# Two transformer layers: gated FFNs around a three-branch token mixer

A Trainium2 kernel in Tile, and a series of changes to it. Each change is traced through the code, then its result is given.

The kernel runs two layers over 256 tokens of width 1024, each with a gated FFN, a mixer of three branches (dilated attention, sink attention, decay retention) and a second FFN, with a residual and a layer norm after each. Weights stream through `wst`, and ScalarE and VectorE split them into high and low parts, so that every product with a weight is three matmuls accumulated in the `acc` banks. Branch work is written as generators: `mm_unit` with `tick=True` calls `tick` after its half unit, and `tick` first steps `self.pairs` and that half's tasks and then may start one from the FIFO `self.waiting`. Scratch tiles share slots by tag, such as two `an`, one `af`, eight `slab`, two `va`, and in PSUM two `S`, one `U` and one `T`. Tile inserts the semaphores and gives a tile its slot at its first write.

## The inputs

The reference program's inputs, by name, type and shape:

~~~text
x: float32 [1, 256, 1024]
positions: int32 [1, 256]
w_in: float32 [2, 1024, 14336]
gate_bias: float32 [2, 3072]
attn_sinks: float32 [2, 16]
w_proj_a: float32 [2, 768, 1024]
w_proj_b: float32 [2, 1024, 1024]
w_proj_c: float32 [2, 1024, 1024]
w_out: float32 [2, 1024, 1024]
ffn1_up: float32 [2, 1024, 5632]
ffn1_down: float32 [2, 2816, 1024]
ffn2_up: float32 [2, 1024, 5632]
ffn2_down: float32 [2, 2816, 1024]
ln1_g: float32 [2, 1024]
ln1_b: float32 [2, 1024]
ln2_g: float32 [2, 1024]
ln2_b: float32 [2, 1024]
ln3_g: float32 [2, 1024]
ln3_b: float32 [2, 1024]
~~~

## The kernel

This version passes the check below.

~~~python
import math
from collections import deque
from contextlib import ExitStack
import numpy as np
import concourse.bass as bass
import concourse.tile as tile
from concourse import mybir
F32 = mybir.dt.float32
F32R = mybir.dt.float32r
BF16 = mybir.dt.bfloat16
I32 = mybir.dt.int32
AF = mybir.ActivationFunctionType
OP = mybir.AluOpType
PS = bass.MemoryType.PSUM
S, D, DEPTH, DFF = 256, 1024, 2, 2816
NA, HB, HC = 12, 16, 8
ALPHA = float(np.float32((2.0 * DEPTH) ** 0.25))
EPS = float(np.float32(1e-5))
NEG = -1e30
AW = 768
OFF_QB = 9 * AW
OFF_KB = OFF_QB + 1024
OFF_CQ = OFF_KB + 256
OFF_CK = OFF_CQ + 512
OFF_CV = OFF_CK + 512
OFF_CG = OFF_CV + 1024
OFF_G = OFF_CG + 1024
NEAR_ORDER = np.concatenate([np.arange(r, 128, 4) for r in range(4)])
HEAD_ORDER = np.array([16 * (n // 32) + n % 16 + 32 * (n % 32 // 16) for n in range(64)])
SWAP = [i ^ 16 for i in range(32)]
def up_cols(j):
    return np.concatenate([np.arange(256 * j, 256 * j + 256), DFF + np.arange(256 * j, 256 * j + 256)])
def a_cols(part, s):
    return part * AW + 256 * s + np.arange(256)
def roped(cols):
    return cols.reshape(-1, 64)[:, HEAD_ORDER].reshape(-1)
def mixer_chunks():
    out = []
    for n in range(2):
        out.append(("cv", n, OFF_CV + 512 * n + np.arange(512)))
    out.append(("cq", 0, roped(OFF_CQ + np.arange(512))))
    out.append(("ck", 0, roped(OFF_CK + np.arange(512))))
    for n in range(2):
        out.append(("bq", n, roped(OFF_QB + 512 * n + np.arange(512))))
    aqk = lambda s, g: out.append(("aqk", (s, g), np.concatenate([roped(a_cols(3 * g, s)), roped(a_cols(3 * g + 1, s))])))
    out.append(("bkv", 0, np.concatenate([roped(OFF_KB + np.arange(128)), OFF_KB + 128 + np.arange(128), a_cols(2, 0)])))
    for n in range(2):
        out.append(("cg", n, OFF_CG + 512 * n + np.arange(512)))
    for s in range(3):
        for g in range(3):
            aqk(s, g)
        if s == 1:
            out.append(("av0", 0, np.concatenate([a_cols(2, 1), a_cols(2, 2)])))
        out.append(("avf", s, np.concatenate([a_cols(5, s), a_cols(8, s)])))
    return out
def k_groups(kt):
    r = kt % 4
    return ([(0, r)] if r else []) + [(k, 4) for k in range(r, kt, 4)]
def plan():
    out = []
    std = lambda n: 512 * n + np.arange(512)
    def ffn(w):
        for j in range(11):
            out.append((w + "_up", "up", j, up_cols(j), 8))
        for n in range(2):
            out.append((w + "_down", "down", n, std(n), 22))
    ffn("ffn1")
    for kind, arg, cols in mixer_chunks():
        out.append(("w_in", kind, arg, cols, 8))
    gate = lambda b, n: out.append(("w_in", "gate", (b, n), OFF_G + 1024 * b + std(n), 8))
    proj = lambda b, n, w, kt: out.append((w, "proj", (b, n), std(n), kt))
    for n in range(2):
        proj(1, n, "w_proj_b", 8)
    for n in range(2):
        gate(1, n)
    for b, w, kt in ((2, "w_proj_c", 8), (0, "w_proj_a", 6)):
        for n in range(2):
            gate(b, n)
            proj(b, n, w, kt)
    for n in range(2):
        out.append(("w_out", "out", n, std(n), 8))
    ffn("ffn2")
    return out
def unit_order():
    p = plan()
    units = [(c, k, n) for c, (_, _, _, _, kt) in enumerate(p) for k, n in k_groups(kt)]
    return p, units
def masks():
    i = np.arange(256)
    near = 128 + NEAR_ORDER[:, None] - i
    far = np.arange(128)[:, None] % 64 - i[:64]
    d = i[128:, None] - i
    ok = [(near >= 0) & (near <= 128), far >= 0, (far >= 0) & (far % 4 == 0), (d >= 0) & (d <= 127)]
    return np.ascontiguousarray(np.where(np.concatenate(ok, axis=1), 0.0, NEG).astype(np.float32))
def decay():
    f = np.float32
    h = np.arange(HC, dtype=f)
    lg = np.log1p(-np.exp2(f(-5.0) - h))
    i = np.arange(256, dtype=f)
    rel = i[None, :] - np.arange(128, dtype=f)[:, None]
    t = np.exp(lg[:, None, None] * np.maximum(rel, f(0.0)))
    t = np.where(rel >= 0, t, f(0.0)) * f(0.125)
    return np.ascontiguousarray(t.transpose(1, 0, 2)).astype(f)
class Kernel:
    PREP = 3
    STAGE = 3
    SLABS = 8
    def __init__(self, ctx, tc, a):
        self.tc, self.nc, self.a = tc, tc.nc, a
        self.ctx = ctx
        pool = lambda n, **k: ctx.enter_context(tc.tile_pool(name=n, **k))
        self.per = pool("per", bufs=1)
        self.wst = pool("wst", bufs=self.STAGE)
        self.whl = pool("whl", bufs=4)
        self.sml = pool("sml", bufs=4)
        self.acc = pool("acc", bufs=4, space=PS)
        self.pt = pool("pt", bufs=1, space=PS)
        self.p1 = pool("p1", bufs=1, space=PS)
        self.tasks, self.fresh = [[], []], []
        self.pairs = []
        self.last = -3
        self.waiting = deque()
        self.now = 0
    def start(self, gen):
        self.fresh.append(gen)
    def queue(self, gen, kind):
        self.waiting.append((self.now + 2, gen, kind))
    def step(self, gens):
        alive = []
        for g in gens:
            try:
                next(g)
                alive.append(g)
            except StopIteration:
                pass
        return alive
    def tick(self, half):
        self.pairs = self.step(self.pairs)
        alive = self.step(self.tasks[half])
        kind = self.waiting and self.waiting[0][0] <= self.now and self.waiting[0][2]
        if kind and {"two": half == 1, "pair": self.now >= self.last + 3, "quad": not self.pairs}[kind]:
            g = self.waiting.popleft()[1]
            next(g)
            (alive if kind == "two" else self.pairs).append(g)
            self.last = self.now
        self.tasks[half] = alive + self.fresh
        self.fresh = []
        self.now += 1
    def busy(self):
        return self.waiting or self.fresh or self.pairs or self.tasks[0] or self.tasks[1]
    def drain(self):
        while self.busy():
            self.tick(0)
            self.tick(1)
    def build_units(self):
        self.chunks, self.units = [], []
        off = 0
        for l in range(DEPTH):
            p, us = unit_order()
            base = len(self.chunks)
            for c, (w, kind, arg, cols, kt) in enumerate(p):
                self.chunks.append(dict(layer=l, gemm=w, kind=kind, arg=arg, kt=kt, left=[0, 0], ps=[None, None],
                                        idx=c))
            for c, k, n in us:
                self.units.append((base + c, k, n, off))
                off += 128 * n * 512
        for c, k, n, _ in self.units:
            self.chunks[c]["left"][0] += 1
            self.chunks[c]["left"][1] += 1
        self.dma_next = 0
        self.hi_next = self.lo_next = 0
        self.staged, self.ready = {}, {}
    def dma_until(self, u):
        while self.dma_next <= min(u, len(self.units) - 1):
            _, _, n, off = self.units[self.dma_next]
            t = self.wst.tile([128, 4, 512], F32, name="ws")
            w = self.a["w"]
            src = bass.AP(tensor=w.tensor, offset=w.offset + off, ap=[[n * 512, 128], [1, n * 512]])
            self.nc.sync.dma_start(t[:, :n].rearrange("p k n -> p (k n)"), src)
            self.staged[self.dma_next] = t
            self.dma_next += 1
    def dma_early(self, v, k):
        _, _, n, off = self.units[v]
        if k == 0:
            self.staged[v] = self.wst.tile([128, 4, 512], F32, name="ws")
            self.ready[v] = tuple(self.whl.tile([128, 4, 512], F32R, name=x) for x in ("wh", "wl"))
            self.dma_next = self.hi_next = self.lo_next = v + 1
        w = self.a["w"]
        self.nc.sync.dma_start(self.staged[v][:, k], bass.AP(tensor=w.tensor, offset=w.offset + off + 512 * k,
                                                             ap=[[n * 512, 128], [1, 512]]))
    def split_early(self, v, ks):
        for k in ks:
            self.split(*(x[:, k] for x in self.ready[v]), self.staged[v][:, k])
        if k == 3:
            self.dma_until(v + self.STAGE)
    def hi_until(self, u):
        while self.hi_next <= min(u, len(self.units) - 1):
            v = self.hi_next
            n = self.units[v][2]
            self.dma_until(v)
            wh = self.whl.tile([128, 4, 512], F32R, name="wh")
            wl = self.whl.tile([128, 4, 512], F32R, name="wl")
            self.ready[v] = (wh, wl)
            self.nc.scalar.activation(wh[:, :n], self.staged[v][:, :n], AF.Copy)
            self.hi_next += 1
    def lo_until(self, u):
        self.hi_until(u)
        while self.lo_next <= min(u, len(self.units) - 1):
            v = self.lo_next
            n = self.units[v][2]
            ws = self.staged.pop(v)
            wh, wl = self.ready[v]
            self.nc.vector.tensor_tensor(wl[:, :n], ws[:, :n], wh[:, :n].bitcast(F32), op=OP.subtract)
            self.lo_next += 1
            self.dma_until(v + self.STAGE)
    def mm_unit(self, u, t, mid=None, tick=False):
        nc = self.nc
        c, k0, n, _ = self.units[u]
        ch = self.chunks[c]
        if ch["ps"][t] is None:
            ch["ps"][t] = self.acc.tile([128, 512], F32, name="acc")
        ps = ch["ps"][t]
        wh, wl = self.ready[u]
        if k0 == 0 and t == 0:
            if ch["kind"] == "avf" and ch["arg"] == 2:
                assert self.b_done == 4
                self.queue_yT(1, 8)
            elif ch["kind"] == "gate" and ch["arg"] == (2, 0):
                self.queue_yT(2, 8)
            elif ch["kind"] == "gate" and ch["arg"] == (0, 0):
                self.drain()
                self.queue_yT(0, 6)
        ch["left"][t] -= 1
        parts = self.parts(ch, t)
        for i, (c0, c1, f) in enumerate(parts):
            for k in range(n):
                if mid and k == n // 2:
                    mid()
                pairs = f(k0 + k, wh[:, k], wl[:, k])
                for j, (a, b) in enumerate(pairs):
                    first = k0 + k == 0 and i == 0 and j == 0
                    last = ch["left"][t] == 0 and k == n - 1 and j == 2
                    nc.tensor.matmul(ps[:, c0:c1], a, b, start=first, stop=last, skip_group_check=len(parts) > 1)
        if tick:
            self.tick(t)
        if ch["left"][t] == 0:
            getattr(self, "done_" + ch["kind"])(ch, t, ps)
            ch["ps"][t] = None
    def parts(self, ch, t):
        kind = ch["kind"]
        def pairs(k):
            if kind == "down":
                return self.hT[0][:, k], self.hT[1][:, k]
            if kind in ("proj", "out"):
                hi, lo = (self.mT if kind == "out" else self.yT[ch["arg"][0]])[k // 4]
                return hi[:, k % 4], lo[:, k % 4]
            return self.xT[0][:, k], self.xT[1][:, k]
        def tokens(i, order, c0=0, c1=512):
            def f(k, wh, wl):
                h, l = (order(v, i) for v in pairs(k))
                return (l, wh[:, c0:c1]), (h, wl[:, c0:c1]), (h, wh[:, c0:c1])
            return f
        def channels(b):
            def f(k, wh, wl):
                h, l = pairs(k)
                c = slice(128 * b, 128 * b + 128)
                return (wl[:, c], h), (wh[:, c], l), (wh[:, c], h)
            return f
        nat = lambda v, i: v[:, 128 * i:128 * i + 128]
        if kind in ("cq", "ck", "bq", "aqk", "gate", "proj") or kind == "up" and ch["arg"] > 1 or kind == "bkv" and t == 0:
            return [(256 * b, 256 * b + 256, channels(2 * t + b)) for b in range(2)]
        if kind == "bkv":
            return [(256 * i, 256 * i + 256, tokens(i, nat, 256)) for i in range(2)]
        return [(0, 512, tokens(t, nat))]
    def setup(self):
        nc, a = self.nc, self.a
        self.x = [self.per.tile([128, 1024], F32, name=f"x{t}") for t in range(2)]
        self.ident = self.per.tile([128, 128], F32, name="ident")
        load = lambda t, n: nc.sync.dma_start(self.x[t][:, 512 * n:512 * n + 512],
                                              a["x"][128 * t:128 * t + 128, 512 * n:512 * n + 512])
        nc.scalar.dma_start(self.ident, a["ident"])
        load(0, 0)
        self.dma_early(0, 0)
        load(0, 1)
        for k in range(1, 4):
            self.dma_early(0, k)
        load(1, 0)
        load(1, 1)
        for v in (1, 2):
            for k in range(4):
                self.dma_early(v, k)
        self.dma_until(self.STAGE - 1)
        self.xT = [self.per.tile([128, 8, 256], F32R, name=f"xT{i}") for i in range(2)]
        self.mask = self.per.tile([128, 640], F32, name="mask")
        self.sink = self.per.tile([128, DEPTH, HB], F32, name="sink")
        self.nhalf = self.per.tile([128, 4], F32, name="nhalf")
        nc.vector.memset(self.nhalf, -0.5)
        self.cos = self.per.tile([128, 256], F32, name="cos")
        self.sin = self.per.tile([128, 256], F32, name="sin")
        self.gbias = self.per.tile([128, DEPTH, 3, 8], F32, name="gbias")
        self.st = [self.per.tile([128, 2, 6], F32, name=f"st{t}") for t in range(2)]
    def warm_up(self, n):
        if n == 6:
            self.zero = self.fp.tile([128, 512], BF16, name="zero")
            self.nc.vector.memset(self.zero, 0.0)
            self.warm = self.p1.tile([128, 512], F32, name="S", bufs=2)
        for _ in range(n):
            self.nc.tensor.matmul(self.warm, self.zero[:, :128], self.zero, start=True, stop=True)
    def late_setup(self):
        nc, a, p = self.nc, self.a, self.fp
        sk, ps = a["attn_sinks"], a["pos"]
        pos = p.tile([128, 256], I32, name="pos")
        freq = p.tile([128, 2], F32, name="freq")
        for _ in range(4):
            yield
        q = nc.sync
        q.dma_start(pos, bass.AP(tensor=ps.tensor, offset=ps.offset, ap=[[0, 128], [1, 256]]))
        q.dma_start(freq, a["freq"])
        q.dma_start(self.gbias.rearrange("p l b n -> p (l b n)"), a["gate_bias"])
        q.dma_start(self.sink, bass.AP(tensor=sk.tensor, offset=sk.offset, ap=[[0, 128], [HB, DEPTH], [1, HB]]))
        q.dma_start(self.mask, a["mask"])
        for _ in range(6):
            yield
        ang = p.tile([128, 256], F32, name="ang")
        n = p.tile([128, 256], F32, name="n")
        nc.vector.tensor_copy(n, pos)
        nc.vector.tensor_scalar(ang, n, freq[:, 0:1], None, op0=OP.mult)
        yield
        nc.vector.tensor_scalar(n, ang, float(1.0 / (2.0 * math.pi)), None, op0=OP.mult)
        nc.vector.tensor_scalar(n, n, 12582912.0, None, op0=OP.add)
        nc.vector.tensor_scalar(n, n, 12582912.0, None, op0=OP.subtract)
        yield
        rest = 2.0 * math.pi
        for bits in (7, 7, 7, 24):
            u = 2.0 ** (math.floor(math.log2(rest)) - bits + 1)
            part = round(rest / u) * u if bits == 24 else math.floor(rest / u) * u
            rest -= part
            nc.vector.scalar_tensor_tensor(ang, n, -float(part), ang, op0=OP.mult, op1=OP.add)
        yield
        lim = 3.1415925
        nc.vector.tensor_scalar(ang, ang, lim, -lim, op0=OP.min, op1=OP.max)
        nc.scalar.activation(self.sin, ang, AF.Sin, scale=freq[:, 1:2])
        nc.vector.tensor_scalar(n, ang, -1.0, None, op0=OP.mult)
        nc.vector.tensor_tensor(ang, ang, n, op=OP.max)
        yield
        nc.vector.tensor_scalar(ang, ang, -1.0, math.pi / 2.0, op0=OP.mult, op1=OP.add)
        nc.scalar.activation(self.cos, ang, AF.Sin)
        yield
    def load_gain(self, queue, which, l, tiles):
        self.g, self.b = tiles
        for t, n in ((self.g, "g"), (self.b, "b")):
            v = self.a[f"ln{which}_{n}"]
            queue.dma_start(t, bass.AP(tensor=v.tensor, offset=v.offset + l * D, ap=[[0, 128], [1, D]]))
    def split(self, hi, lo, ps):
        self.nc.scalar.activation(hi, ps, AF.Copy)
        self.nc.vector.tensor_tensor(lo, ps, hi.bitcast(F32), op=OP.subtract)
    def x_transposes(self, t, js=(0, 1)):
        nc = self.nc
        for j in js:
            pool, tag, n = ((self.pt, "T", 1), (self.p1, "S", 2))[j]
            ps = pool.tile([128, 4, 128], F32, name=tag, bufs=n)
            for k in range(4):
                c = 512 * j + 128 * k
                nc.tensor.transpose(ps[:, k], self.x[t][:, c:c + 128], self.ident)
            sl = lambda v: v[:, 4 * j:4 * j + 4, 128 * t:128 * t + 128]
            self.split(sl(self.xT[0]), sl(self.xT[1]), ps)
    def residual(self, t, n, ps, scale):
        nc = self.nc
        xs = self.x[t][:, 512 * n:512 * n + 512]
        nc.vector.scalar_tensor_tensor(xs, xs, scale, ps, op0=OP.mult, op1=OP.add)
        nc.vector.bn_stats(self.st[t][:, n], xs)
    def norm(self, t, eps):
        nc = self.nc
        mv = self.sml.tile([128, 2], F32, name="mv")
        nc.vector.bn_aggr(mv, self.st[t])
        rs = self.sml.tile([128, 1], F32, name="rs")
        nc.vector.tensor_scalar(rs, mv[:, 1:2], eps, None, op0=OP.add)
        nc.gpsimd.tensor_tensor(rs, rs, self.nhalf[:, 0:1], op=OP.pow)
        for n in range(2):
            sl = slice(512 * n, 512 * n + 512)
            xs = self.x[t][:, sl]
            nc.vector.scalar_tensor_tensor(xs, xs, mv[:, 0:1], self.g[:, sl], op0=OP.subtract, op1=OP.mult)
            nc.vector.scalar_tensor_tensor(xs, xs, rs, self.b[:, sl], op0=OP.mult, op1=OP.add)
    def done_up(self, ch, t, ps):
        nc, j = self.nc, ch["arg"]
        if j > 1:
            if t == 0:
                self.sa = self.fp.tile([128, 512], F32, name="sa", bufs=2)
                nc.scalar.activation(self.sa, ps, AF.Silu)
                return
            h = self.fp.tile([128, 2, 256], F32, name="h", bufs=2)
            nc.vector.tensor_tensor(h, self.sa, ps, op=OP.mult)
            self.split(self.hT[0][:, 2 * j:2 * j + 2], self.hT[1][:, 2 * j:2 * j + 2], h)
            return
        sa = self.fp.tile([128, 512], F32, name="sa", bufs=2)[:, :256]
        nc.scalar.activation(sa, ps[:, :256], AF.Silu)
        if t == 0:
            self.h = self.fp.tile([128, 2, 256], F32, name="h", bufs=2)
        nc.vector.tensor_tensor(self.h[:, t], sa, ps[:, 256:], op=OP.mult)
        if t == 1:
            self.start(self.h_transposes(j, self.h))
    def h_transposes(self, j, h):
        nc = self.nc
        ps = self.pt.tile([128, 2, 256], F32, name="T")
        for b in range(2):
            for t in range(2):
                nc.tensor.transpose(ps[:, b, 128 * t:128 * t + 128], h[:, t, 128 * b:128 * b + 128], self.ident)
        self.split(self.hT[0][:, 2 * j:2 * j + 2], self.hT[1][:, 2 * j:2 * j + 2], ps)
        yield
    def done_down(self, ch, t, ps):
        n = ch["arg"]
        self.residual(t, n, ps, 2.0 * ALPHA)
        if n == 1:
            self.norm(t, 4.0 * EPS)
    def rope(self, dst, ps):
        nc = self.nc
        n = ps.shape[1]
        t1, t2 = (self.mp.tile([128, 2, 256], F32, name="rt", bufs=3)[:, :n] for _ in range(2))
        trig = lambda v: v[:, None, :].to_broadcast([128, n, 256])
        nc.vector.stream_shuffle(t2, ps, SWAP)
        nc.vector.tensor_tensor(t1, ps, trig(self.cos), op=OP.mult)
        nc.vector.tensor_tensor(t2, t2, trig(self.sin), op=OP.mult)
        dst(t1, t2)
    def roped(self, half, ps, slab, order="nat"):
        dst = slab[:, 2 * half:2 * half + 2]
        ps = ps.rearrange("p (b t) -> p b t", b=2)
        def add(t1, t2):
            if order == "nat":
                self.nc.vector.tensor_tensor(dst, t1, t2, op=OP.add)
                return
            for b in range(2):
                if order == "quad":
                    v = lambda x: x[:, b].rearrange("p (a c) -> p c a", c=4)
                    d = dst[:, b].rearrange("p (c a) -> p c a", c=4)
                else:
                    v = lambda x: x[:, b].rearrange("p (t a c) -> p t c a", t=2, c=4)
                    d = dst[:, b].rearrange("p (t c a) -> p t c a", t=2, c=4)
                self.nc.vector.tensor_tensor(d, v(t1), v(t2), op=OP.add)
        self.rope(add, ps)
    def new_slab(self):
        return self.mp.tile([128, 4, 256], F32, name="slab", bufs=self.SLABS)
    def new_y(self, form="p (t c) -> p t c", n=2):
        d = dict(zip("bt" if n == 8 else "tc", (n, 2048 // n)))
        return self.mp.tile([128, 2048], F32, name="y", bufs=3).rearrange(form, **d)
    def done_aqk(self, ch, t, ps):
        s, g = ch["arg"]
        if t == 0:
            self.aqk[s, g] = self.new_slab()
        self.roped(t, ps, self.aqk[s, g], "quad" if g else "nat" if t else "near")
    def done_av0(self, ch, t, ps):
        if t == 0:
            self.vn = self.mp.tile([128, 2, 2, 256], F32, name="vn")
        self.nc.scalar.activation(self.vn[:, :, t], ps.rearrange("p (s c) -> p s c", s=2), AF.Copy)
    def done_avf(self, ch, t, ps):
        nc, s = self.nc, ch["arg"]
        if t == 0:
            self.vf[s] = self.mp.tile([128, 4, 256], F32, name="va", bufs=2)
            self.stage = self.new_slab().rearrange("p (t g) c -> p t g c", t=2)
        nc.scalar.activation(self.stage[:, t], ps.rearrange("p (g c) -> p g c", g=2), AF.Copy)
        for r in range(4):
            for g in range(2):
                p0 = 64 * g + 32 * t
                nc.gpsimd.dma_start(self.vf[s][p0:p0 + 32, r], self.stage[r::4, t, g])
        if t == 1:
            self.queue(self.a_quad(s), "quad")
    def done_bkv(self, ch, t, ps):
        nc = self.nc
        if t == 1:
            self.y[0] = self.new_y("p (b t) -> p b t", 8)
            nc.scalar.activation(self.y[0][:, 6:8], ps.rearrange("p (t c) -> p t c", t=2), AF.Copy)
            for n in range(2):
                for b in range(4):
                    self.queue(self.b_pair(n, b), "pair")
            return
        self.kb = self.mp.tile([128, 2, 256], F32, name="kb")
        self.vb = self.mp.tile([128, 2, 128], F32, name="vb")
        def add(t1, t2):
            for n in range(2):
                r = slice(64 * n, 64 * n + 64)
                for e in range(2):
                    nc.vector.tensor_tensor(self.kb[64 * e:64 * e + 64, n], t1[r, 0], t2[r, 0], op=OP.add)
        self.rope(add, ps[:, None, :256])
        vT = self.mp.tile([128, 512], F32, name="rt", bufs=3)
        nc.scalar.activation(vT[:, :256], ps[:, 256:], AF.Copy)
        self.start(self.vb_task(vT))
    def vb_task(self, vT):
        nc = self.nc
        ps = self.pt.tile([128, 2, 128], F32, name="T")
        for t in range(2):
            nc.tensor.transpose(ps[:, t], vT[:, 128 * t:128 * t + 128], self.ident)
        nc.scalar.activation(self.vb, ps, AF.Copy)
        yield
    def probs(self, spare=False):
        p = self.far_probs() if spare else self.mp.tile([128, 768], F32, name="an", bufs=2)
        return p[:, :768].rearrange("p (e k) -> p e k", e=2)
    def far_probs(self):
        return self.mp.tile([128, 1024], F32, name="af")
    def two_S(self):
        return [self.p1.tile([128, 512], F32, name="S", bufs=2) for _ in range(2)]
    def transpose_p(self, P, lo, hi, spare=False):
        nc = self.nc
        ps = self.p1.tile([128, 512], F32, name="S", bufs=2) if spare else self.pt.tile([128, 512], F32, name="T")
        for i in range(lo, hi):
            nc.tensor.transpose(ps[:, 128 * (i - lo):128 * (i - lo) + 128], P[:, 128 * i:128 * i + 128], self.ident)
        nc.scalar.activation(P[:, 128 * lo:128 * hi], ps[:, :128 * (hi - lo)], AF.Copy)
    def pair_scores(self, q, k):
        Sp = self.two_S()
        for t in range(2):
            for e in range(2):
                r = slice(64 * e, 64 * e + 64)
                self.nc.tensor.matmul(Sp[e][:, 128 * t:128 + 256 * t], q[r, 128 * t:128 * t + 128],
                                      k[r, :128 * t + 128], start=True, stop=True)
        return Sp
    def masked(self, P, Sp, mask, mx):
        self.nc.vector.tensor_tensor_reduce(out=P, in0=Sp, in1=mask, op0=OP.add, op1=OP.max, scale=1.0, scalar=-3e38,
                                            accum_out=mx)
    def exp(self, P, nm, den):
        self.nc.scalar.activation(P, P, AF.Exp, bias=nm, scale=0.125, accum_out=den)
    TILES = (slice(0, 128), slice(128, 384))
    def near_scores(self, s, b, stat):
        nc = self.nc
        k = self.aqk[s, 0]
        Sp = self.pair_scores(k[:, b], k[:, 2 + b])
        P = self.probs()
        mx = self.sml.tile([128, 2, 2], F32, name="mx")
        for e in range(2):
            for t in range(2):
                self.masked(P[:, e, self.TILES[t]], Sp[e][:, self.TILES[t]], self.mask[:, 128 - 128 * t:256], mx[:, t, e:e + 1])
        nc.vector.tensor_scalar(stat[:, 0, :, 2 * b:2 * b + 2], mx, -0.125, None, op0=OP.mult)
        for e in range(2):
            h = 2 * b + e
            for t in range(2):
                self.exp(P[:, e, self.TILES[t]], stat[:, 0, t, h:h + 1], stat[:, 1, t, h:h + 1])
        return P
    def far_scores(self, s, stat):
        nc = self.nc
        Sp = self.two_S()
        for b in range(2):
            for rp in range(2):
                for g in range(2):
                    k = self.aqk[s, g + 1]
                    c0 = 256 * b + 128 * rp + 64 * g
                    for e in range(2):
                        for c in range(2):
                            r = slice(64 * e, 64 * e + 64)
                            tq = slice(64 * (2 * rp + c), 64 * (2 * rp + c) + 64)
                            nc.tensor.matmul(Sp[e][64 * c:64 * c + 64, c0:c0 + 64], k[r, b, tq], k[r, 2 + b, tq],
                                             start=True, stop=True)
        P = self.far_probs()
        mx = self.sml.tile([128, 2, 4], F32, name="fx")
        for b in range(2):
            for e in range(2):
                h = 2 * b + e
                for rp in range(2):
                    c0 = 256 * b + 128 * rp
                    self.masked(P[:, 256 * h + 128 * rp:256 * h + 128 * rp + 128], Sp[e][:, c0:c0 + 128],
                                self.mask[:, 256:384], mx[:, rp, h:h + 1])
        nc.vector.tensor_scalar(stat[:, 0], mx, -0.125, None, op0=OP.mult)
        for h in range(4):
            for rp in range(2):
                self.exp(P[:, 256 * h + 128 * rp:256 * h + 128 * rp + 128], stat[:, 0, rp, h:h + 1], stat[:, 1, rp, h:h + 1])
        return P
    def a_quad(self, s):
        nc = self.nc
        new = lambda n: self.sml.tile([128, 2, 2, 4], F32, name=n, bufs=2)
        near, far, moved, f, w = (new(n) for n in ("near", "far", "moved", "af", "aw"))
        places = [(slice(32 * r, 32 * r + 32), t, slice(64 * (r % 2) + 32 * t, 64 * (r % 2) + 32 * t + 32), r // 2)
                  for r in range(4) for t in range(2)]
        P = []
        for b in range(2):
            P.append(self.near_scores(s, b, near))
            yield
            yield
        for rows, t, to, rp in places:
            nc.gpsimd.tensor_copy(moved[to, :, rp], near[rows, :, t])
        F = self.far_scores(s, far)
        yield
        top = self.sml.tile([128, 2, 4], F32, name="top", bufs=2)
        nc.vector.tensor_tensor(top, moved[:, 0], far[:, 0], op=OP.min)
        for g, x in enumerate((moved, far)):
            nc.vector.tensor_tensor(f[:, g], top, x[:, 0], op=OP.subtract)
        nc.scalar.activation(f, f, AF.Exp)
        for g, x in enumerate((moved, far)):
            nc.vector.tensor_tensor(w[:, g], f[:, g], x[:, 1], op=OP.mult)
        nc.vector.tensor_tensor(top, w[:, 0], w[:, 1], op=OP.add)
        nc.vector.reciprocal(top, top)
        for g in range(2):
            nc.vector.tensor_tensor(f[:, g], f[:, g], top, op=OP.mult)
        fn = self.sml.tile([128, 2, 4], F32, name="fn", bufs=2)
        for rows, t, to, rp in places:
            nc.scalar.activation(fn[rows, t], f[to, 0, rp], AF.Copy)
        yield
        for b in range(2):
            for e in range(2):
                for t in range(2):
                    sl = P[b][:, e, self.TILES[t]]
                    nc.scalar.activation(sl, sl, AF.Copy, scale=fn[:, t, 2 * b + e:2 * b + e + 1])
        for h in range(4):
            for rp in range(2):
                sl = F[:, 256 * h + 128 * rp:256 * h + 128 * rp + 128]
                nc.scalar.activation(sl, sl, AF.Copy, scale=f[:, 1, rp, h:h + 1])
        yield
        for x, n in ((P[0], 6), (P[1], 6), (F, 8)):
            x = x.rearrange("p e k -> p (e k)") if n == 6 else x
            self.transpose_p(x, 0, 4)
            self.transpose_p(x, 4, n, spare=True)
            yield
        yield
        self.a_values(s, P, F)
    def a_values(self, s, P, F):
        nc = self.nc
        U = self.p1.tile([128, 2, 256], F32, name="U")
        near = self.y[0][:, 6:8] if s == 0 else self.vn[:, s - 1]
        mm = lambda out, v, p, first, last: nc.tensor.matmul(out, v, p, start=first, stop=last, skip_group_check=True)
        for b in range(2):
            head = lambda e: (U[64 * e:64 * e + 64, b], slice(64 * (2 * b + e), 64 * (2 * b + e) + 64), P[b][:, e],
                              F[:, 256 * (2 * b + e):256 * (2 * b + e) + 256])
            for e in range(2):
                u, v, p, _ = head(e)
                mm(u.rearrange("p (r t a) -> p t r a", r=4, t=2), near[:, 0, v], p[:, 0:256], True, False)
            for e in range(2):
                u, v, p, _ = head(e)
                mm(u.rearrange("p (r t a) -> p t r a", r=4, t=2)[:, 1], near[:, 1, v], p[:, 256:384], False, False)
            for r in range(4):
                for e in range(2):
                    u, v, _, p = head(e)
                    mm(u[:, 64 * r:64 * r + 64], self.vf[s][:, r, v], p[:, 64 * r:64 * r + 64], False, r == 3)
        nc.scalar.activation(self.y[0][:, 2 * s:2 * s + 2].rearrange("p b (a r) -> p b r a", r=4),
                             U.rearrange("p b (r a) -> p b r a", r=4), AF.Copy)
    def done_bq(self, ch, t, ps):
        n = ch["arg"]
        if t == 0:
            self.bq[n] = self.new_slab()
            if n == 0:
                self.y[1] = self.new_y("p (b t) -> p b t", 8)
        self.roped(t, ps, self.bq[n])
    def b_pair(self, n, b):
        nc, l = self.nc, self.layer
        Sp = self.pair_scores(self.bq[n][:, b], self.kb[:, n])
        P = self.b_p[n, b] = self.probs((4 * n + b) % 3 == 2)
        mx, nm, den, es = (self.sml.tile([128, 2, 2], F32, name=x) for x in ("bmx", "bnm", "bden", "bes"))
        h = 8 * n + 2 * b
        for e in range(2):
            sk = self.sink[:, l, h + e:h + e + 1]
            for t in range(2):
                self.masked(P[:, e, self.TILES[t]], Sp[e][:, self.TILES[t]], self.mask[:, 512 - 128 * t:640], mx[:, e, t:t + 1])
            nc.vector.tensor_scalar(mx[:, e], mx[:, e], 0.125, sk, op0=OP.mult, op1=OP.max)
        nc.vector.tensor_scalar(nm, mx, -1.0, None, op0=OP.mult)
        for e in range(2):
            sk = self.sink[:, l, h + e:h + e + 1]
            for t in range(2):
                self.exp(P[:, e, self.TILES[t]], nm[:, e, t:t + 1], den[:, e, t:t + 1])
            nc.scalar.activation(es[:, e], mx[:, e], AF.Exp, bias=sk, scale=-1.0)
        yield
        nc.vector.tensor_tensor(den, den, es, op=OP.add)
        nc.vector.reciprocal(den, den)
        for e in range(2):
            for t in range(2):
                sl = P[:, e, self.TILES[t]]
                nc.scalar.activation(sl, sl, AF.Copy, scale=den[:, e, t:t + 1])
        yield
        x = P.rearrange("p e k -> p (e k)")
        self.transpose_p(x, 0, 4)
        yield
        self.transpose_p(x, 4, 6)
        if b % 2 == 0:
            return
        yield
        U = self.p1.tile([128, 2, 256], F32, name="U")
        v = self.vb[:, :, 64 * n:64 * n + 64]
        for i in range(2):
            p = self.b_p[n, b - 1 + i]
            for j in range(2):
                for e in range(2):
                    u = U[64 * e:64 * e + 64, i]
                    nc.tensor.matmul(u[:, 128 * j:], v[:, j], p[:, e, 256 * j:256 + 128 * j], start=j == 0, stop=j == 1,
                                     skip_group_check=True)
        nc.scalar.activation(self.y[1][:, 4 * n + b - 1:4 * n + b + 1], U, AF.Copy)
        self.b_done += 1
    def done_cq(self, ch, t, ps):
        if t == 0:
            self.cqk = [self.new_slab(), None]
        self.roped(t, ps, self.cqk[0])
    def done_ck(self, ch, t, ps):
        if t == 0:
            self.cqk[1] = self.new_slab()
        self.roped(t, ps, self.cqk[1])
        if t == 1:
            for p in range(HC // 2):
                self.queue(self.c_pair(p), "two")
            self.dec = []
            for i in range(2):
                d = self.new_slab()
                self.nc.gpsimd.dma_start(d, self.a["decay"][:, 4 * i:4 * i + 4])
                self.dec.append(d)
    def done_cg(self, ch, t, ps):
        nc, n = self.nc, ch["arg"]
        assert self.c_done >= 4 * n + 4
        z = self.mp.tile([128, 512], F32, name="rt", bufs=3)
        nc.scalar.activation(z, ps, AF.Silu)
        y = self.y[2][:, t, 512 * n:512 * n + 512]
        nc.vector.tensor_tensor(y, y, z, op=OP.mult)
    def done_cv(self, ch, t, ps):
        n = ch["arg"]
        if n == 0 and t == 0:
            self.y[2] = self.new_y()
        if t == 0:
            self.cv[n] = self.mp.tile([128, 4, 256], F32, name="va", bufs=2).rearrange("p (t a) c -> p t (a c)", t=2)
        self.nc.scalar.activation(self.cv[n][:, t], ps, AF.Copy)
    def c_pair(self, p):
        nc = self.nc
        Sp = self.two_S()
        Q, K = ([x[64 * e:64 * e + 64, p] for e in range(2)] for x in self.cqk)
        for e in range(2):
            nc.tensor.matmul(Sp[e][:, 0:256], K[e][:, 0:128], Q[e], start=True, stop=True)
        for e in range(2):
            nc.tensor.matmul(Sp[e][:, 256:384], K[e][:, 128:256], Q[e][:, 128:256], start=True, stop=True)
        A = self.probs(p == 2)
        for e in range(2):
            h = 2 * p + e
            dec = self.dec[h // 4][:, h % 4]
            nc.vector.tensor_tensor(A[:, e, 0:256], Sp[e][:, 0:256], dec, op=OP.mult)
            nc.vector.tensor_tensor(A[:, e, 256:384], Sp[e][:, 256:384], dec[:, 0:128], op=OP.mult)
        yield
        yield
        U = self.p1.tile([128, 2, 2, 128], F32, name="U")
        for e in range(2):
            h = 2 * p + e
            v = self.cv[h // 4][:, :, 128 * (h % 4):128 * (h % 4) + 128]
            nc.tensor.matmul(U[:, 0, e], A[:, e, 0:128], v[:, 0], start=True, stop=True)
            nc.tensor.matmul(U[:, 1, e], A[:, e, 128:256], v[:, 0], start=True, stop=False)
            nc.tensor.matmul(U[:, 1, e], A[:, e, 256:384], v[:, 1], start=False, stop=True)
        st = self.sml.tile([128, 4, 6], F32, name="cst", bufs=2)
        mv = self.sml.tile([128, 4, 2], F32, name="cmv", bufs=2)
        r = self.y[2].rearrange("p t (h d) -> p t h d", d=128)[:, :, 2 * p:2 * p + 2]
        nc.scalar.activation(r, U, AF.Copy)
        yield
        for i in range(4):
            nc.vector.bn_stats(st[:, i], r[:, i // 2, i % 2])
            nc.vector.bn_aggr(mv[:, i], st[:, i:i + 1])
        rs = self.sml.tile([128, 4], F32, name="crs", bufs=2)
        nc.vector.tensor_scalar(rs, mv[:, :, 1], EPS, None, op0=OP.add)
        nc.gpsimd.tensor_tensor(rs, rs, self.nhalf, op=OP.pow)
        yield
        for i in range(4):
            nc.vector.tensor_scalar(r[:, i // 2, i % 2], r[:, i // 2, i % 2], mv[:, i, 0:1], rs[:, i:i + 1],
                                    op0=OP.subtract, op1=OP.mult)
        self.c_done = 2 * p + 2
        yield
    def pair(self):
        return tuple(self.mp.tile([128, 4, 256], F32R, name="slab", bufs=self.SLABS) for _ in range(2))
    def queue_yT(self, br, nb):
        self.yT[br] = {}
        for half in range(2):
            self.tasks[half].append(self.yT_task(br, range(2 * half, nb, 4)))
    def yT_task(self, br, blocks):
        nc = self.nc
        for b in blocks:
            if b // 4 not in self.yT[br]:
                self.yT[br][b // 4] = self.pair()
            if br == 2:
                ps = self.pt.tile([128, 2, 256], F32, name="T")
                for i in range(2):
                    for t in range(2):
                        nc.tensor.transpose(ps[:, i, 128 * t:128 * t + 128],
                                            self.y[br][:, t, 128 * (b + i):128 * (b + i) + 128], self.ident)
            else:
                ps = self.y[br][:, b:b + 2]
            hi, lo = self.yT[br][b // 4]
            self.split(hi[:, b % 4:b % 4 + 2], lo[:, b % 4:b % 4 + 2], ps)
            yield
    def done_gate(self, ch, t, ps):
        nc, (br, n) = self.nc, ch["arg"]
        g = self.mp.tile([128, 512], F32, name="rt", bufs=3)
        self.gate[n, t] = g
        for i in range(2):
            sl = slice(256 * i, 256 * i + 256)
            b = 4 * n + 2 * t + i
            nc.scalar.activation(g[:, sl], ps[:, sl], AF.Sigmoid, bias=self.gbias[:, ch["layer"], br, b:b + 1])
        if br == 1:
            m = self.m[:, 2 * n + t]
            nc.vector.tensor_tensor(m, m, g, op=OP.mult)
    def done_proj(self, ch, t, ps):
        nc, (br, n) = self.nc, ch["arg"]
        if br == 1 and n == 0 and t == 0:
            self.m = self.mp.tile([128, 2048], F32, name="y", bufs=3).rearrange("p (n c) -> p n c", n=4)
        m = self.m[:, 2 * n + t]
        if br == 1:
            nc.scalar.activation(m, ps, AF.Copy)
            return
        g = self.gate[n, t]
        nc.vector.tensor_tensor(g, ps, g, op=OP.mult)
        nc.vector.tensor_tensor(m, m, g, op=OP.add)
        if br == 0:
            if t == 0:
                self.mT.append(self.pair())
            hi, lo = self.mT[n]
            self.split(hi[:, 2 * t:2 * t + 2], lo[:, 2 * t:2 * t + 2], m.rearrange("p (b t) -> p b t", b=2))
            if n == 1 and t == 1:
                self.load_gain(self.nc.gpsimd, 2, ch["layer"], [self.mp.tile([128, 1024], F32, name="slab", bufs=self.SLABS)
                                                for _ in range(2)])
    def done_out(self, ch, t, ps):
        n = ch["arg"]
        self.residual(t, n, ps, ALPHA)
        if n == 1:
            self.norm(t, EPS)
    def open_phase(self, kind, l):
        es = ExitStack()
        if kind == "ffn":
            self.fp = es.enter_context(self.tc.tile_pool(name="ffn", bufs=1, reuse_waits="tile"))
            self.hT = [self.fp.tile([128, 22, 256], F32R, name=f"hT{i}") for i in range(2)]
        else:
            self.mp = es.enter_context(self.tc.tile_pool(name="mix", bufs=1, reuse_waits="tile"))
            self.layer = l
            self.aqk, self.vf, self.y, self.bq = {}, {}, {}, {}
            self.b_p, self.cv, self.yT, self.gate = {}, {}, {}, {}
            self.b_done = 0
            self.mT = []
        return es
    def run(self):
        self.build_units()
        self.setup()
        W = 3
        which = {"ffn1": 1, "mix": 2, "ffn2": 3}
        phases = []
        for u, (c, _, _, _) in enumerate(self.units):
            ph = (self.chunks[c]["layer"], self.phase_name(c))
            if not phases or phases[-1][0] != ph:
                phases.append([ph, u, u])
            phases[-1][2] = u + 1
        for i, ((l, name), s, e) in enumerate(phases):
            es = self.open_phase("mix" if name == "mix" else "ffn", l)
            if i == 0:
                first = s + 1
                self.warm_up(6)
                for j in range(2):
                    self.x_transposes(0, (j,))
                    if j == 0:
                        self.warm_up(3)
                    self.split_early(0, (2 * j, 2 * j + 1))
                self.mm_unit(0, 0, lambda: (self.x_transposes(1), self.split_early(1, range(4))))
                self.mm_unit(0, 1)
                self.split_early(2, range(4))
                self.lo_until(W)
                self.start(self.late_setup())
            else:
                first = s + W
                for u in (s, s + 1):
                    self.mm_unit(u, 0)
                self.mm_unit(s + 2, 0, lambda: (self.x_transposes(1), self.hi_until(s + W)))
                self.lo_until(s + W)
                for j in range(W):
                    self.mm_unit(s + j, 1, tick=True)
                    self.lo_until(s + W + j)
                    self.hi_until(s + W + j + 1)
            for u in range(first, e - W):
                if u == s + 8 and name != "mix":
                    self.load_gain(self.nc.sync, which[name], l, [self.fp.tile([128, 1024], F32, name=f"gain{j}") for j in range(2)])
                self.mm_unit(u, 0, tick=True)
                self.hi_until(u + 3)
                self.mm_unit(u, 1, tick=True)
                self.lo_until(u + 3)
            self.drain()
            for u in range(e - W, e):
                self.mm_unit(u, 0)
                if u == e - 2:
                    self.lo_until(e)
            for j in range(W):
                if j == W - 1:
                    self.lo_until(e + 1)
                    if i + 1 < len(phases):
                        self.x_transposes(0)
                    self.lo_until(e + 2)
                self.mm_unit(e - W + j, 1)
            es.close()
        for t in range(2):
            for n in range(2):
                sl = slice(512 * n, 512 * n + 512)
                self.nc.sync.dma_start(self.a["out"][0, 128 * t:128 * t + 128, sl], self.x[t][:, sl])
    def phase_name(self, c):
        g = self.chunks[c]["gemm"]
        return g[:4] if g.startswith("ffn") else "mix"
def build(tc, a):
    with ExitStack() as ctx:
        k = Kernel(ctx, tc, a)
        ctx.enter_context(tc.manual_schedule())
        k.run()
def host_arrays(inputs):
    f = np.float32
    get = lambda n: np.asarray(inputs[n])
    w = []
    for l in range(DEPTH):
        p, us = unit_order()
        mats = {g: get({"ffn1_up": "ffn1_up", "ffn1_down": "ffn1_down"}.get(g, g))[l] for g in {c[0] for c in p}}
        for c, k, n in us:
            g, _, _, cols, _ = p[c]
            u = mats[g][128 * k:128 * (k + n)][:, cols]
            w.append(np.ascontiguousarray(u.reshape(n, 128, 512).transpose(1, 0, 2)).reshape(-1))
    pos = get("positions").astype(np.int32).reshape(S)
    arrays = {
        "x": np.ascontiguousarray(get("x").reshape(S, D)),
        "w": np.concatenate(w),
        "pos": np.ascontiguousarray(pos),
        "freq": freq(),
        "gate_bias": np.ascontiguousarray(get("gate_bias").reshape(DEPTH * 24, 128).T),
        "mask": masks(),
        "decay": decay(),
        "ident": np.eye(128, dtype=f),
    }
    for n in ("attn_sinks", "ln1_g", "ln1_b", "ln2_g", "ln2_b", "ln3_g", "ln3_b"):
        arrays[n] = np.ascontiguousarray(get(n))
    return arrays
def freq():
    inv = np.power(np.float32(10000.0), -np.arange(32, dtype=np.float32) / np.float32(32)).astype(np.float32)
    c = HEAD_ORDER[np.arange(128) % 64]
    return np.ascontiguousarray(np.stack([inv[c % 32], np.where(c < 32, -1.0, 1.0)], axis=1).astype(np.float32))
def kernel(**inputs):
    import concourse.bacc as _bacc
    from concourse.bass_utils import run_bass_kernel_spmd as _run
    nc = _bacc.Bacc("TRN2", target_bir_lowering=False, num_devices=1)
    arrays, aps = {}, {}
    for name, v in host_arrays(inputs).items():
        arrays[f"in_{name}_dram"] = v
        aps[name] = nc.dram_tensor(f"in_{name}_dram", v.shape, mybir.dt.from_np(v.dtype), kind="ExternalInput").ap()
    aps["out"] = nc.dram_tensor("out_0_dram", (1, S, D), F32, kind="ExternalOutput").ap()
    with tile.TileContext(nc) as tc:
        build(tc, aps)
    r = _run(nc, [arrays], core_ids=[0])
    return r.results[0]["out_0_dram"]
~~~

## The check

Each version is built for the chip and then run in the instruction-level simulator with its race detector on. The run must end, and the outputs must be finite and agree with the reference within bounds. A version can fail by a data race (a PSUM bank conflict among them), a semaphore race, a deadlock, NaN or inf, wrong values, a read of memory that it has not written, or a refusal by the build. The simulator fills memory that was never written with NaN and refuses most reads of bytes that still belong to an earlier tile. Tile gives a tile its slot at its first write; tiles of one tag take their slots in the order in which the code first writes them, while other ready work may be reordered; a deadlock over slots is found when the kernel is built.

## Change 1, to the kernel above

~~~diff
--- before.py
+++ after.py
@@ -118,7 +118,6 @@
         self.p1 = pool("p1", bufs=1, space=PS)
         self.tasks, self.fresh = [[], []], []
         self.pairs = []
-        self.last = -3
         self.waiting = deque()
         self.now = 0
     def start(self, gen):
@@ -138,11 +137,10 @@
         self.pairs = self.step(self.pairs)
         alive = self.step(self.tasks[half])
         kind = self.waiting and self.waiting[0][0] <= self.now and self.waiting[0][2]
-        if kind and {"two": half == 1, "pair": self.now >= self.last + 3, "quad": not self.pairs}[kind]:
+        if kind == "quad" and not self.pairs or kind and kind != "quad" and half == 1:
             g = self.waiting.popleft()[1]
             next(g)
             (alive if kind == "two" else self.pairs).append(g)
-            self.last = self.now
         self.tasks[half] = alive + self.fresh
         self.fresh = []
         self.now += 1
@@ -267,11 +265,12 @@
                 return (wl[:, c], h), (wh[:, c], l), (wh[:, c], h)
             return f
         nat = lambda v, i: v[:, 128 * i:128 * i + 128]
+        quad = lambda v, i: v.rearrange("p (a c) -> p c a", c=4)[:, 2 * i:2 * i + 2]
         if kind in ("cq", "ck", "bq", "aqk", "gate", "proj") or kind == "up" and ch["arg"] > 1 or kind == "bkv" and t == 0:
             return [(256 * b, 256 * b + 256, channels(2 * t + b)) for b in range(2)]
         if kind == "bkv":
             return [(256 * i, 256 * i + 256, tokens(i, nat, 256)) for i in range(2)]
-        return [(0, 512, tokens(t, nat))]
+        return [(0, 512, tokens(t, quad if kind == "avf" else nat))]
     def setup(self):
         nc, a = self.nc, self.a
         self.x = [self.per.tile([128, 1024], F32, name=f"x{t}") for t in range(2)]
@@ -468,9 +467,6 @@
         if t == 1:
             self.y[0] = self.new_y("p (b t) -> p b t", 8)
             nc.scalar.activation(self.y[0][:, 6:8], ps.rearrange("p (t c) -> p t c", t=2), AF.Copy)
-            for n in range(2):
-                for b in range(4):
-                    self.queue(self.b_pair(n, b), "pair")
             return
         self.kb = self.mp.tile([128, 2, 256], F32, name="kb")
         self.vb = self.mp.tile([128, 2, 128], F32, name="vb")
@@ -490,8 +486,10 @@
             nc.tensor.transpose(ps[:, t], vT[:, 128 * t:128 * t + 128], self.ident)
         nc.scalar.activation(self.vb, ps, AF.Copy)
         yield
-    def probs(self, spare=False):
-        p = self.far_probs() if spare else self.mp.tile([128, 768], F32, name="an", bufs=2)
+    def probs(self):
+        i = self.n_probs % 3
+        self.n_probs += 1
+        p = self.far_probs() if i == 2 else self.mp.tile([128, 768], F32, name="an", bufs=2)
         return p[:, :768].rearrange("p (e k) -> p e k", e=2)
     def far_probs(self):
         return self.mp.tile([128, 1024], F32, name="af")
@@ -571,10 +569,10 @@
             P.append(self.near_scores(s, b, near))
             yield
             yield
+        F = self.far_scores(s, far)
+        yield
         for rows, t, to, rp in places:
-            nc.gpsimd.tensor_copy(moved[to, :, rp], near[rows, :, t])
-        F = self.far_scores(s, far)
-        yield
+            nc.vector.tensor_copy(moved[to, :, rp], near[rows, :, t])
         top = self.sml.tile([128, 2, 4], F32, name="top", bufs=2)
         nc.vector.tensor_tensor(top, moved[:, 0], far[:, 0], op=OP.min)
         for g, x in enumerate((moved, far)):
@@ -588,17 +586,17 @@
             nc.vector.tensor_tensor(f[:, g], f[:, g], top, op=OP.mult)
         fn = self.sml.tile([128, 2, 4], F32, name="fn", bufs=2)
         for rows, t, to, rp in places:
-            nc.scalar.activation(fn[rows, t], f[to, 0, rp], AF.Copy)
+            nc.vector.tensor_copy(fn[rows, t], f[to, 0, rp])
         yield
         for b in range(2):
             for e in range(2):
                 for t in range(2):
                     sl = P[b][:, e, self.TILES[t]]
-                    nc.scalar.activation(sl, sl, AF.Copy, scale=fn[:, t, 2 * b + e:2 * b + e + 1])
+                    nc.vector.tensor_scalar(sl, sl, fn[:, t, 2 * b + e:2 * b + e + 1], None, op0=OP.mult)
         for h in range(4):
             for rp in range(2):
                 sl = F[:, 256 * h + 128 * rp:256 * h + 128 * rp + 128]
-                nc.scalar.activation(sl, sl, AF.Copy, scale=f[:, 1, rp, h:h + 1])
+                nc.vector.tensor_scalar(sl, sl, f[:, 1, rp, h:h + 1], None, op0=OP.mult)
         yield
         for x, n in ((P[0], 6), (P[1], 6), (F, 8)):
             x = x.rearrange("p e k -> p (e k)") if n == 6 else x
@@ -637,7 +635,7 @@
     def b_pair(self, n, b):
         nc, l = self.nc, self.layer
         Sp = self.pair_scores(self.bq[n][:, b], self.kb[:, n])
-        P = self.b_p[n, b] = self.probs((4 * n + b) % 3 == 2)
+        P = self.b_p[n, b] = self.probs()
         mx, nm, den, es = (self.sml.tile([128, 2, 2], F32, name=x) for x in ("bmx", "bnm", "bden", "bes"))
         h = 8 * n + 2 * b
         for e in range(2):
@@ -657,7 +655,7 @@
         for e in range(2):
             for t in range(2):
                 sl = P[:, e, self.TILES[t]]
-                nc.scalar.activation(sl, sl, AF.Copy, scale=den[:, e, t:t + 1])
+                nc.vector.tensor_scalar(sl, sl, den[:, e, t:t + 1], None, op0=OP.mult)
         yield
         x = P.rearrange("p e k -> p (e k)")
         self.transpose_p(x, 0, 4)
@@ -700,6 +698,10 @@
         nc.scalar.activation(z, ps, AF.Silu)
         y = self.y[2][:, t, 512 * n:512 * n + 512]
         nc.vector.tensor_tensor(y, y, z, op=OP.mult)
+        if n == 1 and t == 1:
+            for i in range(2):
+                for b in range(4):
+                    self.queue(self.b_pair(i, b), "pair")
     def done_cv(self, ch, t, ps):
         n = ch["arg"]
         if n == 0 and t == 0:
@@ -715,7 +717,7 @@
             nc.tensor.matmul(Sp[e][:, 0:256], K[e][:, 0:128], Q[e], start=True, stop=True)
         for e in range(2):
             nc.tensor.matmul(Sp[e][:, 256:384], K[e][:, 128:256], Q[e][:, 128:256], start=True, stop=True)
-        A = self.probs(p == 2)
+        A = self.probs()
         for e in range(2):
             h = 2 * p + e
             dec = self.dec[h // 4][:, h % 4]
@@ -814,7 +816,7 @@
             self.layer = l
             self.aqk, self.vf, self.y, self.bq = {}, {}, {}, {}
             self.b_p, self.cv, self.yT, self.gate = {}, {}, {}, {}
-            self.b_done = 0
+            self.b_done = self.n_probs = 0
             self.mT = []
         return es
     def run(self):
~~~

The change reorders the token columns feeding avf matmuls, rotates probs buffers by a counter, starts b_pair tasks after done_cg, and moves rescaling to VectorE. Two things are to be checked: whether the rows done_avf copies from self.stage into self.vf are the tokens far_scores' probabilities refer to, and whether each a_quad's P tiles and F can hold their `an` and `af` slots together.

In `tokens`, `order(v, i)` is the left member of each pair, and `mm_unit` passes it as `a`, the stationary operand. Under `quad`, PSUM row 64c+a of half t is token 4a+2t+c. `self.stage[r::4, t, g]` still takes every fourth row, which is right only when row p is token 128t+p, so `self.vf` would hold wrong tokens.

Four c_pairs and eight b_pairs use counts 0 to 11, and the second a_quad's near tiles use 14 and 15. Since 14 % 3 is 2, its `P[0]` holds the one `af` slot until `a_values`, which reads `F`, while `F` needs that slot first: a circle.

Both faults lie behind a refusal. `quad` takes half of the 256 adjacent elements of `self.xT[0][:, k]` as [128, 2, 64] with free steps 1 and 4. Merging needs an outer step of 64 × 4 = 256, so two free dimensions remain, and a stationary operand is a [K, M] pattern with one. The first `avf` matmul is refused as it is traced, before `done_avf` runs or queues any a_quad.

Verdict: the build refuses it.

Result: the version was refused by the build.

~~~text
AssertionError: matmul: the stationary operand (lhsT) lowers to [[2048, 128], [1, 2], [4, 64]], which must be a [K, M] pattern with exactly one free dimension (got 3 dims including the partition dim); slice or rearrange lhsT so its free dims merge (the compiler back end: "RHS AP can only have one free dimension")
  line 929, in kernel: build(tc, aps)
  line 889, in build: k.run()
  line 861, in run: self.mm_unit(u, 0, tick=True)
  line 241, in mm_unit: nc.tensor.matmul(ps[:, c0:c1], a, b, start=first, stop=last, skip_group_check=len(parts) > 1)
~~~

## Change 2, to the kernel above

~~~diff
--- before.py
+++ after.py
@@ -118,7 +118,6 @@
         self.p1 = pool("p1", bufs=1, space=PS)
         self.tasks, self.fresh = [[], []], []
         self.pairs = []
-        self.last = -3
         self.waiting = deque()
         self.now = 0
     def start(self, gen):
@@ -138,11 +137,10 @@
         self.pairs = self.step(self.pairs)
         alive = self.step(self.tasks[half])
         kind = self.waiting and self.waiting[0][0] <= self.now and self.waiting[0][2]
-        if kind and {"two": half == 1, "pair": self.now >= self.last + 3, "quad": not self.pairs}[kind]:
+        if kind == "quad" and not self.pairs or kind and kind != "quad" and half == 1:
             g = self.waiting.popleft()[1]
             next(g)
             (alive if kind == "two" else self.pairs).append(g)
-            self.last = self.now
         self.tasks[half] = alive + self.fresh
         self.fresh = []
         self.now += 1
@@ -468,9 +466,6 @@
         if t == 1:
             self.y[0] = self.new_y("p (b t) -> p b t", 8)
             nc.scalar.activation(self.y[0][:, 6:8], ps.rearrange("p (t c) -> p t c", t=2), AF.Copy)
-            for n in range(2):
-                for b in range(4):
-                    self.queue(self.b_pair(n, b), "pair")
             return
         self.kb = self.mp.tile([128, 2, 256], F32, name="kb")
         self.vb = self.mp.tile([128, 2, 128], F32, name="vb")
@@ -571,10 +566,10 @@
             P.append(self.near_scores(s, b, near))
             yield
             yield
+        F = self.far_scores(s, far)
+        yield
         for rows, t, to, rp in places:
-            nc.gpsimd.tensor_copy(moved[to, :, rp], near[rows, :, t])
-        F = self.far_scores(s, far)
-        yield
+            nc.vector.tensor_copy(moved[to, :, rp], near[rows, :, t])
         top = self.sml.tile([128, 2, 4], F32, name="top", bufs=2)
         nc.vector.tensor_tensor(top, moved[:, 0], far[:, 0], op=OP.min)
         for g, x in enumerate((moved, far)):
@@ -588,17 +583,17 @@
             nc.vector.tensor_tensor(f[:, g], f[:, g], top, op=OP.mult)
         fn = self.sml.tile([128, 2, 4], F32, name="fn", bufs=2)
         for rows, t, to, rp in places:
-            nc.scalar.activation(fn[rows, t], f[to, 0, rp], AF.Copy)
+            nc.vector.tensor_copy(fn[rows, t], f[to, 0, rp])
         yield
         for b in range(2):
             for e in range(2):
                 for t in range(2):
                     sl = P[b][:, e, self.TILES[t]]
-                    nc.scalar.activation(sl, sl, AF.Copy, scale=fn[:, t, 2 * b + e:2 * b + e + 1])
+                    nc.vector.tensor_scalar(sl, sl, fn[:, t, 2 * b + e:2 * b + e + 1], None, op0=OP.mult)
         for h in range(4):
             for rp in range(2):
                 sl = F[:, 256 * h + 128 * rp:256 * h + 128 * rp + 128]
-                nc.scalar.activation(sl, sl, AF.Copy, scale=f[:, 1, rp, h:h + 1])
+                nc.vector.tensor_scalar(sl, sl, f[:, 1, rp, h:h + 1], None, op0=OP.mult)
         yield
         for x, n in ((P[0], 6), (P[1], 6), (F, 8)):
             x = x.rearrange("p e k -> p (e k)") if n == 6 else x
@@ -657,7 +652,7 @@
         for e in range(2):
             for t in range(2):
                 sl = P[:, e, self.TILES[t]]
-                nc.scalar.activation(sl, sl, AF.Copy, scale=den[:, e, t:t + 1])
+                nc.vector.tensor_scalar(sl, sl, den[:, e, t:t + 1], None, op0=OP.mult)
         yield
         x = P.rearrange("p e k -> p (e k)")
         self.transpose_p(x, 0, 4)
@@ -700,6 +695,10 @@
         nc.scalar.activation(z, ps, AF.Silu)
         y = self.y[2][:, t, 512 * n:512 * n + 512]
         nc.vector.tensor_tensor(y, y, z, op=OP.mult)
+        if n == 1 and t == 1:
+            for i in range(2):
+                for b in range(4):
+                    self.queue(self.b_pair(i, b), "pair")
     def done_cv(self, ch, t, ps):
         n = ch["arg"]
         if n == 0 and t == 0:
~~~

The change queues b_pair tasks from done_cg, starts them only on half 1, and moves a_quad's statistics copies and the probability rescaling to VectorE, with the moved copies after far_scores. Two things are to be checked: whether each b_pair's `an` or `af` slot has had its last read issued before its next first write, and whether the self.bq slabs are released before later `slab` tiles need them.

`tick` runs `self.step(self.pairs)` before it starts a waiting task, and a "pair" starts only when `half == 1`, so starts are two ticks apart. A task started at tick T issues scores at T, rescaling at T+1 and transposes at T+2 and T+3. An odd task issues at T+4 the U matmuls that read its own P and the preceding one. By `(4 * n + b) % 3 == 2` the eight tasks take an, an, af, an, an, af, an, an. Counted from task 0's start, task 1's U matmuls come at tick 6, ahead of the starts of tasks 3 and 4, which reuse the slots of 0 and 1. Task 3's at tick 10 precede tasks 5 and 6, and task 5's at tick 14 precede task 7.

`SLABS` is 8: two `cqk`, two `dec`, two `bq`, `aqk[0, 0]` and `aqk[0, 1]`. The next four replace `cqk` and `dec`, whose readers `done_cg` asserts were issued. `aqk[1, 2]` is first written after the 27th tick from `done_cg`; the last b_pair reads `self.bq` on the 18th.

Verdict: it passes the check.

Result: the version passed the check.

## Change 3, on top of change 2

~~~diff
--- before.py
+++ after.py
@@ -632,7 +632,7 @@
     def b_pair(self, n, b):
         nc, l = self.nc, self.layer
         Sp = self.pair_scores(self.bq[n][:, b], self.kb[:, n])
-        P = self.b_p[n, b] = self.probs((4 * n + b) % 3 == 2)
+        P = self.b_p[n, b] = self.probs()
         mx, nm, den, es = (self.sml.tile([128, 2, 2], F32, name=x) for x in ("bmx", "bnm", "bden", "bes"))
         h = 8 * n + 2 * b
         for e in range(2):
@@ -714,7 +714,7 @@
             nc.tensor.matmul(Sp[e][:, 0:256], K[e][:, 0:128], Q[e], start=True, stop=True)
         for e in range(2):
             nc.tensor.matmul(Sp[e][:, 256:384], K[e][:, 128:256], Q[e][:, 128:256], start=True, stop=True)
-        A = self.probs(p == 2)
+        A = self.probs()
         for e in range(2):
             h = 2 * p + e
             dec = self.dec[h // 4][:, h % 4]
@@ -813,7 +813,7 @@
             self.layer = l
             self.aqk, self.vf, self.y, self.bq = {}, {}, {}, {}
             self.b_p, self.cv, self.yT, self.gate = {}, {}, {}, {}
-            self.b_done = 0
+            self.b_done = self.n_probs = 0
             self.mT = []
         return es
     def run(self):
~~~

The change drops the spare argument from the probs calls in b_pair and c_pair, so their tiles all come from `an`, and initializes n_probs. Two things are to be checked: whether c_pair(0)'s matmuls into U are issued before c_pair(2) first writes its A, and whether the odd b_pair's U matmuls reading the preceding P can complete without waiting on the next b_pair's masked write.

`probs` chooses by `spare` alone, so these calls all take `an`, with `bufs=2`. A c_pair sits in `self.tasks[1]`, is stepped on half-1 ticks, and one starts per such tick. c_pair(0) starts at half-1 tick 0 and passes two `yield`s, so its U matmuls are issued at half-1 tick 2. `tick` calls `self.step(self.tasks[half])` before `next(g)`, which puts them ahead of c_pair(2)'s first write into that slot.

b_pairs start two ticks apart. An even task started at tick 0 is last read by the odd task's U matmuls at tick 6, while the next task's `masked` write wants its slot at tick 4 and waits. Those of them that read the even task's P come first and need `self.vb`, the `U` bank, and that tile, rescaled at tick 1 and transposed through `T` at ticks 2 and 3. The waiting task holds the `S` tiles and, since `tc.manual_schedule()` fixes every engine's order, also VectorE at its `masked` and ScalarE at its exps; it comes after the odd task for `T`. Its exps are not ready, so the odd task's copy of tick 5, written after them on ScalarE, waits too, and with it the U matmuls that read the odd P. Likely the U matmuls that read the even task's P complete, the slot frees, and `masked` proceeds, then the exps, the copy and the other U matmuls.

Verdict: it passes the check.

Result: the version passed the check.

## Change 4, on top of change 2

~~~diff
--- before.py
+++ after.py
@@ -450,15 +450,13 @@
             self.vn = self.mp.tile([128, 2, 2, 256], F32, name="vn")
         self.nc.scalar.activation(self.vn[:, :, t], ps.rearrange("p (s c) -> p s c", s=2), AF.Copy)
     def done_avf(self, ch, t, ps):
-        nc, s = self.nc, ch["arg"]
+        s = ch["arg"]
         if t == 0:
             self.vf[s] = self.mp.tile([128, 4, 256], F32, name="va", bufs=2)
-            self.stage = self.new_slab().rearrange("p (t g) c -> p t g c", t=2)
-        nc.scalar.activation(self.stage[:, t], ps.rearrange("p (g c) -> p g c", g=2), AF.Copy)
-        for r in range(4):
+        for c in range(2):
             for g in range(2):
-                p0 = 64 * g + 32 * t
-                nc.gpsimd.dma_start(self.vf[s][p0:p0 + 32, r], self.stage[r::4, t, g])
+                self.nc.scalar.activation(self.vf[s][64 * g:64 * g + 64, 2 * t + c],
+                                          ps[64 * c:64 * c + 64, 256 * g:256 * g + 256], AF.Copy)
         if t == 1:
             self.queue(self.a_quad(s), "quad")
     def done_bkv(self, ch, t, ps):
~~~

The change removes the self.stage slab and its DMAs from done_avf, copying 64-row blocks of ps directly into self.vf on ScalarE. Two things are to be checked: whether the `va` slot for self.vf[2] is released by work issued before ScalarE first writes it, and whether each block of self.vf holds, row by row, the tokens that a_values pairs with F.

`va` has `bufs=2`, and its tiles are first written in the order `cv[0]`, `cv[1]`, `vf[0]`, `vf[1]`, `vf[2]`. Number the ticks from `done_cg`'s queueing. The last b_pair starts at tick 17 and ends at 21, where a_quad(0) starts; eleven steps later, at tick 32, `a_values` reads `vf[0]` for the last time. `vf[2]` is first written after tick 50, so its slot is released by work issued earlier.

`parts` gives `avf` the order `tokens(t, nat)`, so row p of `ps` in half t is token 128t+p. The new copy puts `ps[64c+a]` at partition 64g+a of class r = 2t+c, which is token 64r+a. The far slabs are roped in "quad" order, where column 64r+a is token 4a+r. `a_values` pairs `self.vf[s][:, r, v]` with `p[:, 64 * r:64 * r + 64]`, whose partition 64g+a is key 4a+r.

64r+a equals 4a+r only where a = 21r, in 4 of 256 places. At a = 0 the four classes need tokens 0, 1, 2, 3 and hold 0, 64, 128, 192. The far sums are finite and weight the wrong values.

Verdict: it gives wrong values.

Result: the version gave wrong values.

~~~text
output 0 (1, 256, 1024): relative error 4.232e-02 (under 2e-2 is asked for); farthest at (0, 1, 836): -1.184701681137085 for -0.5845633149147034
~~~
